# A change to a kernel

A Trainium2 kernel in raw Bass. Each change is traced through the code before it is run; then its result is given, and at the end why.

## The inputs

From the reference program:

~~~python
D_MODEL = 1024
BATCH = 1
SEQ = 512
DEPTH = 2
EPS = 1e-6
MLSTM_HEADS = 4
MLSTM_HEAD_DIM = 128
MLSTM_WIDTH = MLSTM_HEADS * MLSTM_HEAD_DIM
MLSTM_CHUNK = 128
CONV_GROUPS = 4
CONV_CH = D_MODEL // 2
CONV_K = 3
IN0_WIDTH = 4 * MLSTM_WIDTH + 2 * MLSTM_HEADS + 3 * CONV_CH
MIX0_WIDTH = MLSTM_WIDTH + CONV_CH
SB_HEADS = 16
SB_HEAD_DIM = D_MODEL // SB_HEADS
SB_BLOCK = 128
PEER_HEADS = 8
PEER_NKEYS = 128
PEER_EXPERTS = PEER_NKEYS * PEER_NKEYS
PEER_QDIM = 256
PEER_HALF = PEER_QDIM // 2
PEER_TOPK = 16
PEER_TOKEN_BLOCK = 128
kernel_name = "hybrid_mlstm_conv_stickbreak_peer"
_drawn_inputs = setup_inputs
def setup_inputs(seed: int = 0) -> dict:
    key = jax.random.key(seed)
    ks = iter(jax.random.split(key, 40))
    nrm = lambda shape, s: jax.random.normal(next(ks), shape, jnp.float32) * s
    gain = lambda n: 1.0 + 0.02 * jax.random.normal(next(ks), (n,), jnp.float32)
    D = D_MODEL
    inp = {}
    inp["x"] = nrm((BATCH, SEQ, D), 1.0)
    inp["c"] = nrm((BATCH, D), 1.0)
    inp["l0_ada_w"] = nrm((D, 6 * D), 0.2 * D ** -0.5)
    inp["l0_ada_b"] = nrm((6 * D,), 0.01)
    inp["l0_norm_mix"] = gain(D)
    inp["l0_w_in"] = nrm((D, IN0_WIDTH), D ** -0.5)
    inp["l0_b_igate"] = nrm((MLSTM_HEADS,), 0.5)
    inp["l0_b_fgate"] = jnp.linspace(3.0, 6.0, MLSTM_HEADS, dtype=jnp.float32) + nrm((MLSTM_HEADS,), 0.1)
    inp["l0_conv_w"] = nrm((CONV_K, CONV_CH), CONV_K ** -0.5)
    inp["l0_mlstm_norm"] = gain(MLSTM_WIDTH)
    inp["l0_w_out"] = nrm((MIX0_WIDTH, D), MIX0_WIDTH ** -0.5)
    inp["l0_norm_ffn"] = gain(D)
    inp["l0_peer_wq"] = nrm((D, PEER_HEADS * PEER_QDIM), D ** -0.5)
    inp["l0_peer_k1"] = nrm((PEER_NKEYS, PEER_HALF), PEER_HALF ** -0.5)
    inp["l0_peer_k2"] = nrm((PEER_NKEYS, PEER_HALF), PEER_HALF ** -0.5)
    inp["l0_peer_u"] = nrm((PEER_EXPERTS, D), D ** -0.5)
    inp["l0_peer_v"] = nrm((PEER_EXPERTS, D), PEER_HEADS ** -0.5)
    inp["l1_ada_w"] = nrm((D, 6 * D), 0.2 * D ** -0.5)
    inp["l1_ada_b"] = nrm((6 * D,), 0.01)
    inp["l1_norm_mix"] = gain(D)
    inp["l1_w_qkv"] = nrm((D, 3 * D), D ** -0.5)
    inp["l1_q_norm"] = gain(SB_HEAD_DIM)
    inp["l1_k_norm"] = gain(SB_HEAD_DIM)
    inp["l1_w_out"] = nrm((D, D), D ** -0.5)
    inp["l1_norm_ffn"] = gain(D)
    inp["l1_peer_wq"] = nrm((D, PEER_HEADS * PEER_QDIM), D ** -0.5)
    inp["l1_peer_k1"] = nrm((PEER_NKEYS, PEER_HALF), PEER_HALF ** -0.5)
    inp["l1_peer_k2"] = nrm((PEER_NKEYS, PEER_HALF), PEER_HALF ** -0.5)
    inp["l1_peer_u"] = nrm((PEER_EXPERTS, D), D ** -0.5)
    inp["l1_peer_v"] = nrm((PEER_EXPERTS, D), PEER_HEADS ** -0.5)
    return inp
def setup_inputs(seed=0):
    import zlib
    import numpy as np
    out = dict(_drawn_inputs(seed))
    spreads = {}
    factors = {'l0_b_igate': 43.312,
     'l0_mlstm_norm': 2.868,
     'l1_ada_b': 2.75,
     'l1_norm_mix': 3.281,
     'l1_q_norm': 6.577,
     'l1_k_norm': 6.454,
     'l1_norm_ffn': 10.156}
    for name, (base, spread) in spreads.items():
        noise = np.random.default_rng([zlib.crc32(name.encode()), seed]).standard_normal(out[name].shape)
        drawn = base * np.exp(spread * noise) if base else spread * noise
        out[name] = __import__('jax').numpy.asarray(drawn.astype(out[name].dtype))
    for name, factor in factors.items():
        out[name] = (out[name] * factor).astype(out[name].dtype)
    return out
~~~

## The kernel

This version passes the check below. Parts that the changes do not touch are left out, as marked.

~~~python
from contextlib import ExitStack
import concourse.bass as bass
from concourse import mybir
F32 = mybir.dt.float32
F32R = mybir.dt.float32r
BF16 = mybir.dt.bfloat16
U32 = mybir.dt.uint32
ALU = mybir.AluOpType
ACT = mybir.ActivationFunctionType
AX_X = mybir.AxisListType.X
ds = bass.ds
P = 128
SEQ = 512
D = 1024
DC = D // P
# ... lines 16 to 65 left out
assert Z_AT < Z_HALF
# ... lines 67 to 75 left out
N_OUT = DC
N_WQ = 2 * PH
N_DENSE = 2 * NKEYS
N_QKV = 3 * DC
IN0 = 0
OUT0 = IN0 + N_IN
WQ0 = OUT0 + N_OUT
DENSE0 = WQ0 + N_WQ
QKV1 = DENSE0 + N_DENSE
OUT1 = QKV1 + N_QKV
WQ1 = OUT1 + N_OUT
DENSE1 = WQ1 + N_WQ
N_TILES = DENSE1 + N_DENSE
WQ = (WQ0, WQ1)
DENSE = (DENSE0, DENSE1)
OUTP = (OUT0, OUT1)
RING = 4
LEAD = 3
ADA = 6 * DC
def evacuators():
    dense = "a" * NKEYS + "n" * (NKEYS - DC) + "d" * DC
    layer = "d" * N_OUT + "a" * N_WQ + dense
    return "a" * N_IN + layer + "a" * N_QKV + layer
COUNTS = {"scores": N_WQ, "sc": N_WQ, "ranked": N_WQ, "gate_arg": 1, "gate_exp": 1, "ex": 3, "ex_tp": 3,
          "exT": 5, "hot": QUADS, "one": QUADS, "one_lo": QUADS, "gate_lo": 1, "g_mm": PAIRS_OF_TOKENS, "g_hi": PAIRS_OF_TOKENS, "g_out": PAIRS_OF_TOKENS, "stored0": 16 * PIECES * ((STORED + 1) // 2), "stored1": 16 * PIECES * (STORED // 2), "picked": 2,
          "h_rows": 1, "u_row": 16 * PICKS // U_ROWS, "v_row": 16 * PICKS // V_ROWS, "dotted": PICKS, "z_gel": 2,
          "added": PICKS, "acc": DENSE_C - 1, "y_rows": 2 * DENSE_C, "turned": DC,
          "gel_stored": 16 * (NKEYS // 4 - 1), "unit0": 16 * NKEYS // UNIT - 16, "unit1": 16 * NKEYS // UNIT, "product": NKEYS, "a_hi": NKEYS,
          "acted": NKEYS}
NORMS = ("n0", "f0", "n1", "f1")
HALVED = ("f0", "f1")
HALF = SEQ // 2
HALF_CH = CH // 2
NORM_COUNTS = {"sq": DC, "acc": DC, "var": 1, "std": 1, "root": 1, "rstd": 1, "y": DC, "hi": DC, "lo": DC}
BY_VECTOR = {"n0": 0, "n1": DC // 2}
SHIFT = {"n0": (0, 0), "f0": (0, 3 * DC), "n1": (1, 0), "f1": (1, 3 * DC)}
def counted(layer):
    return {name: n * layer for name, n in COUNTS.items()}
def normed(tag, name):
    def count(t):
        if t in HALVED:
            return DC + 2 if name in ("sq", "acc") else 2 * NORM_COUNTS[name]
        return NORM_COUNTS[name]
    return sum(count(t) for t in NORMS[:NORMS.index(tag)])
LOW_ROW = 32
KEY_AT = [sum(SEQ - n * P for n in range(j + 1, CH)) for j in range(CH)]
KEPT_KEYS = sum(SEQ - n * P for n in range(CH))
# ... lines 123 to 138 stand in the diff
DOTS_AHEAD = 3
LATE_ROWS = 4
EVAC = evacuators()
assert len(EVAC) == N_TILES
def emptied(kind, t):
    return EVAC[:t + 1].count(kind)
def build(nc, stream, x_t, c, ada, ada_b, gains, gate_b, conv_w, mnorm, keys, qk_norm, u0, v0, u1, v1, out_t):
    ctx = ExitStack()
    base = -(-nc.sbuf_base // 64) * 64
    limit = nc.sbuf_usable_end
    place = [base]
    def sb(name, shape, dt=F32):
        size = mybir.dt.size(dt)
        for n in shape[1:]:
            size *= n
        t = nc.alloc_sbuf_tensor_at(name, shape, dt, offset=place[0])
        place[0] += -(-size // 64) * 64
        assert place[0] <= limit, (name, place[0], limit)
        return t
    ident = sb("ident", [P, P])
    identb = sb("identb", [P, P], BF16)
    ones = sb("ones", [P, P])
    mean = sb("mean", [P, 1])
    root_mean = sb("root_mean", [P, CH])
    halfones = sb("halfones", [P, P])
    negtri = sb("negtri", [P, P])
    masked = sb("masked", [P, P], BF16)
    causal = sb("causal", [P, P])
    rowsel_at = place[0]
    rowsel = sb("rowsel", [LOW_ROW + HEADS, HEADS, P], F32R)
    iota = sb("iota", [P, P])
    mod = sb("mod", [P, 2, ADA])
    adab = sb("adab", [P, 2, ADA])
    gain = sb("gain", [P, 4, DC])
    scol = sb("scol", [P, 4, DC])
    g1p = sb("g1p", [P, 4, DC])
    gateb = sb("gateb", [HEADS, 2])
    convw = sb("convw", [P, HEADS, 3])
    mnormc = sb("mnormc", [P, HEADS])
    qkn = sb("qkn", [P, 2])
    keysT = sb("keysT", [P, 2, 2, NKEYS])
    cvec = sb("cvec", [P, D])
    adacol = sb("adacol", [P, 2])
    gain_b = sb("gain_b", [P, DC])
    grant = sb("grant", [P, 1])
# ... lines 184 to 204 left out
    assert place[0] <= limit
# ... lines 206 to 228 left out
    assert place[0] <= arena + 82 * KB
# ... lines 230 to 241 left out
    assert place[0] <= temp_at + 3 * HEADS * SEQ * 4
# ... lines 243 to 252 left out
    assert place[0] <= arena + 64 * KB
# ... lines 254 to 259 left out
    assert place[0] >= arena + 80 * KB
# ... lines 261 to 271 left out
    ada_out = sb("ada_out", [P, ADA_SPARE, D])
    place[0] = arena + 64 * KB
    ada_mid = sb("ada_mid", [P, ADA_SPARE, D])
# ... lines 275 to 296 left out
    assert place[0] <= limit - 4 * SEQ * 4
# ... lines 298 to 309 left out
    assert place[0] <= limit - 4 * DENSE_T * 4 - (limit % 64)
# ... lines 311 to 323 left out
    assert place[0] <= ranked_end
# ... lines 325 to 344 left out
    def S(name):
        if name not in sems:
            sems[name] = ctx.enter_context(nc.semaphore(name))
        return sems[name]
# ... lines 349 to 366 left out
    def _(sp_):
        def load(i, s):
            sp_.dma_start(raw[:, s, :], stream[ds(i * RING + s, 1), :, :].rearrange("a p n -> p (a n)")
                          ).then_inc(landed[s], 16)
        def load_x(q):
            rows = slice(2 * q, 2 * q + 2)
            sp_.dma_start(xT[:, rows, :], x_t[:, rows, :]).then_inc(S(f"x_landed{q}"), 16)
        def load_first_ada(k):
            sp_.dma_start(ada_first[:, k, :, :], ada[0:2 * DC].rearrange("(s k) p n -> k p s n", s=2)[k]
                          ).then_inc(S(f"ada_part{k}"), 16)
        sp_.dma_start(cvec[:], c.partition_broadcast(P)).then_inc(S("c_landed"), 16)
        load_first_ada(0)
        load_x(0)
        load_x(1)
        load_first_ada(1)
        load_x(2)
        load_x(3)
        load(0, 0)
        load(0, 1)
        load_first_ada(2)
        load(0, 2)
        load(0, 3)
        for k in range(3, DC):
            load_first_ada(k)
        def load_after(t, off=0):
            sp_.wait_ge(split_lo, t - RING + 1 + off)
            sp_.dma_start(raw[:, t % RING, :], stream[ds(t + off, 1), :, :].rearrange("a p n -> p (a n)")
                          ).then_inc(landed[t % RING], 16)
        def loads(first, end):
            rounds = (end - first) // RING
            if rounds:
                with sp_.Fori(0, rounds) as i:
                    for t in range(first, first + RING):
                        load_after(t, i * RING)
            for t in range(first + rounds * RING, end):
                load_after(t)
        def load_unit(layer, u):
            past = counted(layer)
            if u >= 2:
                sp_.wait_ge(S("acted"), past["acted"] + UNIT * (u - 1))
            own = ds((u * UNIT - KEPT) % NKEYS, UNIT)
            sp_.dma_start(gates[:, u % 2, :, :, :], g_dram[layer].rearrange("b p e t -> p b e t")[
                :, :, own, :]).then_inc(S(f"unit{u % 2}"), 16)
            if u * UNIT >= KEPT:
                if u == 2:
                    for s in range(4):
                        sp_.wait_ge(S(f"gel_stored{s}"), past["gel_stored"] + 16 * (NKEYS // 4 - 1))
                sp_.dma_start(gin[:, u % 2, :, :], gel_dram[layer].rearrange("e p t -> p e t")[
                    :, own, :]).then_inc(S(f"unit{u % 2}"), 16)
        def stack_head(h):
            m, own = h // 2, slice(HD * (h % 2), HD * (h % 2) + HD)
# ... lines 418 to 424 stand in the diff
                for half, x in enumerate(pair):
                    rows = slice(HD * half, HD * half + HD)
                    sp_.dma_start(stacks[h % 2][rows, n, :].bitcast(F32), x[own, :].bitcast(F32)
                                  ).then_inc(S(f"stacked{h % 2}"), 16)
        done = RING
        for layer in range(2):
            past, v0_ = counted(layer), DENSE[layer] + NKEYS
            if layer:
                for h in range(2):
                    loads(done, QKV1 + STACK_FROM[h])
                    stack_head(h)
                    done = QKV1 + STACK_FROM[h]
                loads(done, OUT1 + LEAD + RING)
                for h in range(2, SB_HEADS):
                    stack_head(h)
                done = OUT1 + LEAD + RING
            loads(done, DENSE[layer] + FIRST_UNIT_AT + UNIT_LEAD)
            for s in range(2):
                sp_.wait_ge(S(f"stored{s}"), past[f"stored{s}"] + 16 * PIECES * ((STORED + 1 - s) // 2))
            for s in range(4):
                sp_.wait_ge(S(f"gel_stored{s}"), past["gel_stored"] + 16 * (2 * UNIT // 4))
            for u in range(2):
                load_unit(layer, u)
            for t in range(DENSE[layer] + FIRST_UNIT_AT + UNIT_LEAD, v0_ + NKEYS):
                u, r = divmod(t - v0_ + 1, UNIT)
                if r == 0 and 2 <= u < NKEYS // UNIT:
                    load_unit(layer, u)
                load_after(t)
            done = v0_ + NKEYS
        sp_.wait_ge(S("out_stored"), 16 * DC)
    @block.gpsimd
    def _(pool):
        def link(ins, n=[0]):
            n[0] += 1
            ins.then_inc(S("pool_link"), 1)
            pool.wait_ge(S("pool_link"), n[0])
        for dst, src in ((adab, ada_b), (gain, gains), (gateb, gate_b), (convw, conv_w), (mnormc, mnorm),
                         (keysT, keys), (qkn, qk_norm)):
            pool.dma_start(dst[:], src).then_inc(S("small_landed"), 16)
        pool.memset(mean[:], 1.0 / D).then_inc(S("mean_ready"), 1)
        pool.memset(eps[:], EPS)
        for t, v in ((ident, 0.0), (identb, 0.0), (ones, 1.0), (halfones, 1.0), (negtri, -1.0),
                     (masked, MASKED), (causal, 1.0)):
            pool.memset(t[:], v)
# ... lines 469 to 473 left out
        link(pool.affine_select(out=sel, in_=sel, compare_op=ALU.not_equal, fill=1.0, base=0,
                                pattern=[[-1, HEADS], [0, P]], channel_multiplier=1))
# ... lines 476 to 565 left out
    def _(act):
# ... lines 567 to 573 left out
        def link(ins, n=[0]):
            n[0] += 1
            ins.then_inc(S("act_link"), 1)
            act.wait_ge(S("act_link"), n[0])
# ... lines 578 to 581 left out
        def ada_load(n):
            b = n % 4
            wait(act, S("ada_used"), n - 3)
            act.dma_start((ada_w, ada_more)[b // 2][:, b % 2, :], ada[2 * DC + n]).then_inc(S(f"ada{b}"), 16)
        def v_ada_load(i):
            act.wait_ge(S("ada_used"), 4 * DC + V_COL + max(i - 1, 0))
            act.dma_start(ada_w[:, i % 2, :], ada[6 * DC + V_COL + i]).then_inc(S(f"ada{i % 2}"), 16)
        def spare_load(tile, col, first, i):
            if i >= ADA_SPARE:
                act.wait_ge(S("ada_used"), 4 * DC + col + i - ADA_SPARE + 1)
            b = (first + i) % ADA_SPARE
            act.dma_start(tile[:, b, :], ada[6 * DC + col + i]).then_inc(S(f"ada_part{b}"), 16)
# ... lines 594 to 605 left out
        def norm(tag):
# ... lines 607 to 609 left out
            for k in range(DC):
                act.wait_ge(S("norm_y"), normed(tag, "y") + k + 1)
                act.activation(h_hi[:, k, :], hw[:, k, :], ACT.Identity, bias=mod[:, l, part + k:part + k + 1]
# ... lines 613 to 635 left out
        def head_work(h, step, beside=None):
# ... lines 637 to 642 left out
            elif step == 2:
# ... lines 644 to 651 left out
            elif step == 3:
# ... lines 653 to 657 left out
        for m in range(N_IN):
# ... lines 659 to 671 left out
            elif which == 0:
                act.activation(qT[:, k, :], b[:], ACT.Copy, scale=float(P) ** -0.5).then_inc(e, 1)
            elif which == 6:
# ... lines 675 to 692 left out
                ada_load(2 * (m - ADA_FROM) + 5)
            if HEADS_FROM <= m < N_IN - 1:
                head_work(*divmod(m - HEADS_FROM, 4), beside=t + 1 + LEAD if m == N_IN - 2 else None)
        def mixed(h):
            act.wait_ge(S("mix"), h + 1)
            act.activation(h_hi[:, h, :], qT[:, h, :], ACT.Copy).then_inc(S("mix_hi"), 1)
        for k in range(1, HEADS):
            conv_high(k)
        high(OUT0 + LEAD)
        for h in range(HEADS - 1):
            mixed(h)
        head_work(HEADS - 1, 3)
        mixed(HEADS - 1)
        def half_square(layer, m, half):
            own, tag = slice(half * HALF, half * HALF + HALF), f"f{layer}"
            if half == 0:
                act.wait_ge(S("x_half"), 2 * layer + m - DC + 3)
            else:
                act.wait_ge(emptied_sem["d"], emptied("d", OUTP[layer] + m))
            act.wait_ge(S("norm_acc"), normed(tag, "acc") + m - 1)
            act.activation(sq[:, m % 2, own], xT[:, m, own], ACT.Square).then_inc(S("norm_sq"), 1)
        def half_root(layer, half):
            own, tag = slice(half * HALF_CH, half * HALF_CH + HALF_CH), f"f{layer}"
            act.wait_ge(S("norm_var"), normed(tag, "var") + half + 1)
            act.activation(root_mean[:, own], root_mean[:, own], ACT.Sqrt).then_inc(S("norm_std"), 1)
        def half_highs(layer, half):
            own, tag = slice(half * HALF, half * HALF + HALF), f"f{layer}"
            l, part = SHIFT[tag]
            for k in range(DC):
                act.wait_ge(S("norm_y"), normed(tag, "y") + half * DC + k + 1)
                act.activation(h_hi[:, k, own], hw[:, k, own], ACT.Identity, bias=mod[:, l, part + k:part + k + 1]
                               ).then_inc(S("norm_hi"), 1)
        def projected_out(layer):
            for m in range(N_OUT):
                t = OUTP[layer] + m
                if m == N_OUT - 2:
                    high(t + LEAD)
                    half_square(layer, m, 0)
                    half_square(layer, m + 1, 0)
                    half_square(layer, m, 1)
                    half_root(layer, 0)
                    high(t + 1 + LEAD)
                    half_square(layer, m + 1, 1)
                    break
# ... lines 737 to 749 stand in the diff
            half_root(layer, 1)
            half_highs(layer, 1)
            def scores_out(m):
                act.wait_ge(S("scores"), past["scores"] + m + 1)
                act.activation(sc[:, m, :, :], misc[m % 2][:].rearrange("p (c n) -> p c n", c=CH),
                               ACT.Copy).then_inc(S("sc"), 1)
            for m in range(N_WQ):
                t = WQ[layer] + m
                high(t + LEAD)
                act.wait_ge(tile_done, t + 1)
                wait(act, S("scores"), past["scores"] + m - 1)
                act.activation(qs[:, m % 2, :], bank[t % RING][:], ACT.Copy
                               ).then_inc(emptied_sem["a"], 1)
                if m:
                    scores_out(m - 1)
            scores_out(N_WQ - 1)
            t0 = DENSE[layer]
            stored = [S(f"gel_stored{s}") for s in range(4)]
            def u_tile(n, off=0, pairs=()):
                t, s = t0 + n, n % 4
                high(t + LEAD, off)
                for p in pairs:
                    gates_high(p)
                act.wait_ge(tile_done, t + 1 + off)
                wait(act, stored[s], past["gel_stored"] + 16 * (n // 4) + off * 4)
                act.activation(gel[:, s, :], bank[t % 2][:, 0:DENSE_T], ACT.Gelu).then_inc(emptied_sem["a"], 1)
                if n < NKEYS - KEPT:
                    act.wait_ge(emptied_sem["a"], emptied("a", t) + off)
                    act.dma_start(gel_dram[layer][ds(n + off, 1)].rearrange("a p t -> p (a t)"), gel[:, s, :]
                                  ).then_inc(stored[s], 16)
                for p in pairs:
                    if p % 2 and p // 2 + 2 < QUADS:
                        low_planes(p // 2 + 2)
            for n in range(4):
                u_tile(n)
            first = 16
            with act.Fori(0, (first - 4) // 4) as i:
                for n in range(4, 8):
                    u_tile(n, i * 4)
            for n in range(first, first + 4):
                u_tile(n)
            act.wait_ge(S("gate_arg"), past["gate_arg"] + 1)
            act.activation(ex[:, 2, :, :], ex[:, 2, :, :], ACT.Exp).then_inc(S("gate_exp"), 1)
            for n in range(first + 4, U_EARLY):
# ... lines 794 to 842 left out
            for v in range(NKEYS):
# ... lines 844 to 851 left out
                if layer == 0 and v % 7 == 0 and v // 7 < V_DOTS:
# ... lines 853 to 865 left out
        peer(0)
        norm("n1")
        act.preload_act_table_set("natural_log_exp_and_others")
        act.activation(negtri_r[:], negtri[:], ACT.Copy)
        act.activation(negones_r[:], ones[:], ACT.Copy, scale=-1.0).then_inc(S("neg"), 1)
        act.activation(half_r[:], halfones[:], ACT.Copy).then_inc(S("half_r"), 1)
        def root(m):
            act.wait_ge(S("qk_ss"), m + 1)
            act.activation(qrs[:], misc[2 + m % 2][:], ACT.Ln, bias=eps[:], scale=1.0 / HD).then_inc(S("qk_ln"), 1)
            act.wait_ge(S("qk_ln"), m + 1)
            act.activation(qrs[:], qrs[:], ACT.Exp, scale=-0.5).then_inc(S("qk_rstd"), 1)
        def v_out(k):
            act.wait_ge(S("av_tp"), k + 1)
            act.activation(av[:, :, k * P:(k + 1) * P], misc[0][:].rearrange("p (c n) -> p c n", c=CH),
                           ACT.Copy).then_inc(S("av_out"), 1)
        def sticks(h, groups):
            for g in groups:
                own = GROUP_KEYS[g]
                act.wait_ge(S("z_abs"), GROUPS * h + g + 1)
                zs = sp[:, h % 2, own]
                act.activation(zs, zs, ACT.Exp, scale=-1.0).then_inc(S("z_exp"), 1)
                act.wait_ge(S("z_exp"), GROUPS * h + g + 1)
                act.activation(zs, zs, ACT.Ln, bias=1.0).then_inc(S("z_ln"), 1)
        for m in range(N_QKV):
            t = QKV1 + m
            high(t + LEAD)
            if m == HEAD_AT[0] + 1:
                sticks(0, range(GROUPS))
            if m == HEAD_AT[1] + 1:
                sticks(1, range(GROUPS - 1))
            act.wait_ge(tile_done, t + 1)
            if m < 2 * DC:
                wait(act, S("qk_done"), m - 1)
                act.activation(qsq[:, m % 2, :], bank[t % RING][:], ACT.Square)
                act.activation(qsq_hi[:, m % 2, :], bank[t % RING][:], ACT.Square)
                act.activation(qf[:, m % 2, :], bank[t % RING][:], ACT.Copy
                               ).then_inc(emptied_sem["a"], 1)
            else:
                if m < 2 * DC + 2:
                    act.wait_ge(S("qk_done"), m - 1)
                wait(act, S("av_tp"), m - 2 * DC - 1)
                act.activation(qf[:, m % 2, :], bank[t % RING][:], ACT.Copy
                               ).then_inc(emptied_sem["a"], 1)
            if 1 <= m <= 2 * DC:
# ... lines 910 to 917 stand in the diff
            wait(act, S("att_out"), h - 1)
            for g, own in enumerate(GROUP_KEYS):
                act.wait_ge(S("logw"), GROUPS * h + g + 1)
                act.activation(att[:, h % 2, own], zgroup(h, g), ACT.Exp).then_inc(S("att"), 1)
        def mixed(h):
            o = HD * (h % 2)
            act.wait_ge(S("att_out"), h + 1)
            act.activation(h_hi[o:o + HD, h // 2, :], obank(h)[o:o + HD, :], ACT.Copy
                           ).then_inc(S("o_hi"), 1)
        for h in range(SB_HEADS):
            if h >= 2:
                sticks(h, range(GROUPS))
            if h >= 1:
                weights(h - 1)
            if h >= 2:
                mixed(h - 2)
        weights(SB_HEADS - 1)
        mixed(SB_HEADS - 2)
        mixed(SB_HEADS - 1)
        projected_out(1)
        peer(1)
        for m in range(DC):
            act.wait_ge(emptied_sem["d"], emptied("d", N_TILES - 1) - DC + m + 1)
            act.dma_start(out_t[:, m, :], xT[:, m, :]).then_inc(S("out_stored"), 16)
    @block.tensor
    def _(pe):
        def tile(t, hi, lo, off=0, ready=None, width=SEQ, more=None):
            b = bank[t % RING]
            pe.wait_ge(split_lo, t + 1 + off)
            if t >= RING:
                k = EVAC[t - RING]
                pe.wait_ge(emptied_sem[k], emptied(k, t - RING) + off)
            for k in range(DC):
                if ready:
                    ready(k)
                wh = w_hi[:, t % RING, k * P:(k + 1) * P]
                wl = w_lo[:, t % RING, k * P:(k + 1) * P]
                out = b[:, 0:width]
                pe.matmul(out, wh, hi(k), start=(k == 0), stop=False)
                pe.matmul(out, wh, lo(k), start=False, stop=False)
                mm = pe.matmul(out, wl, hi(k), start=False, stop=(k == DC - 1))
            if more:
                mm = more(b)
            mm.then_inc(tile_done, 1)
# ... lines 962 to 1041 left out
        def ends_and_first(layer):
            tag, ends, t0 = f"f{layer}", OUTP[layer] + N_OUT - 2, WQ[layer]
# ... lines 1044 to 1134 left out
        def head_work(h, step):
# ... lines 1136 to 1149 left out
            elif step == 1:
# ... lines 1151 to 1160 left out
            elif step == 2:
# ... lines 1162 to 1194 left out
        for m in range(N_IN):
            if m == 0:
                in_tiles()
            elif m >= RING:
# ... lines 1199 to 1245 left out
        for m in range(OUT_FIRST, N_OUT - 2):
            h_tile(OUT0 + m)
        def peer(layer):
# ... lines 1249 to 1256 left out
            for m in range(N_WQ):
                if m == 0:
                    ends_and_first(layer)
                elif m >= 2:
# ... lines 1261 to 1326 left out
        def logits(h, blocks=(3, 2, 1, 0)):
            q, k_hi, k_lo_ = (stacks[h % 2][:, n, :] for n in range(3))
            pe.wait_ge(S(f"stacked{h % 2}"), STACKED * (h // 2 + 1))
            for j in blocks:
# ... lines 1331 to 1340 left out
                elif j < 2:
                    pe.matmul(zq(h, j, j)[:, 0:P], identb[:], masked[:], start=False, stop=True,
                              skip_group_check=True).then_inc(S("z"), 1)
        for m in range(N_QKV):
            if m == 0:
                first_tiles("n1", QKV1)
            elif m >= 2:
# ... lines 1348 to 1398 left out
        for m in range(N_OUT - 2):
# ... lines 1400 to 1402 left out
    def _(dve):
        links = [0]
        def link(ins):
            links[0] += 1
            ins.then_inc(S("dve_link"), 1)
            dve.wait_ge(S("dve_link"), links[0])
        def ada_dot(row, dst):
            dve.tensor_tensor_reduce(row, row, cvec[:], 1.0, 0.0, ALU.mult, ALU.add, dst).then_inc(S("ada_used"), 1)
        def v_mod_dot(i):
            dve.wait_ge(S(f"ada{i % 2}"), 16 * (DC + i // 2 + 1))
            ada_dot(ada_w[:, i % 2, :], mod[:, 1, V_COL + i:V_COL + i + 1])
        def spare_dot(tile, col, r):
            b = r % ADA_SPARE
            dve.wait_ge(S(f"ada_part{b}"), 16 * (r // ADA_SPARE + 2))
            dve.tensor_tensor_reduce(tile[:, b, :], tile[:, b, :], cvec[:], 1.0, 0.0, ALU.mult, ALU.add,
                                     mod[:, 1, col:col + 1]).then_inc(S("ada_used"), 1)
        def biased(first, end):
            return dve.tensor_tensor(mod[:, 1, first:end], mod[:, 1, first:end], adab[:, 1, first:end], ALU.add)
        def columns(n, l, part):
            return dve.scalar_tensor_tensor(out=scol[:, n, :], in0=mod[:, l, part + DC:part + 2 * DC], scalar=1.0,
                                     in1=gain[:, n, :], op0=ALU.add, op1=ALU.mult)
# ... lines 1424 to 1444 left out
        def norm(tag, n):
# ... lines 1446 to 1449 left out
            for k in range(DC):
                dve.wait_ge(S("norm_y"), normed(tag, "y") + k + 1)
                dve.wait_ge(S("norm_hi"), normed(tag, "hi") + k + 1)
                dve.scalar_tensor_tensor(out=h_lo[:, k, :], in0=hw[:, k, :], scalar=mod[:, l, part + k:part + k + 1],
                                         in1=h_hi[:, k, :].bitcast(F32), op0=ALU.add, op1=ALU.subtract
                                         ).then_inc(S("norm_lo"), 1)
        def x_update(t, m, n, off=0, width=SEQ):
# ... lines 1457 to 1460 left out
            dve.scalar_tensor_tensor(out=x, in0=bank[t % RING][:, 0:width], scalar=g1p[:, n, m:m + 1],
                                     in1=x, op0=ALU.mult, op1=ALU.add
                                     ).then_inc(emptied_sem["d"], 1)
        def first_dots(k):
            dve.wait_ge(S(f"ada_part{k}"), 16)
            for n in range(2):
                last = dve.tensor_tensor_reduce(ada_first[:, k, n, :], ada_first[:, k, n, :], cvec[:], 1.0, 0.0,
                                                ALU.mult, ALU.add, mod[:, 0, n * DC + k:n * DC + k + 1])
            link(last)
        def first_columns(k):
            dve.scalar_tensor_tensor(out=scol[:, 0, k:k + 1], in0=mod[:, 0, DC + k:DC + k + 1],
                                     scalar=gain[:, 0, k:k + 1], in1=gain_b[:, k:k + 1], op0=ALU.mult, op1=ALU.add)
            link(dve.tensor_tensor(mod[:, 0, k:k + 1], mod[:, 0, k:k + 1], adab[:, 0, k:k + 1], ALU.add))
# ... lines 1474 to 1477 left out
        link(dve.scalar_tensor_tensor(out=gain_b[:], in0=adab[:, 0, DC:2 * DC], scalar=1.0, in1=gain[:, 0, :],
                                      op0=ALU.add, op1=ALU.mult))
# ... lines 1480 to 1487 left out
        def first_low(k):
            dve.wait_ge(S("norm_hi"), normed("n0", "hi") + k + 1)
            dve.scalar_tensor_tensor(out=h_lo[:, k, :], in0=hw[:, k, :], scalar=mod[:, 0, k:k + 1],
# ... lines 1491 to 1512 left out
        link(dve.scalar_tensor_tensor(out=scanb[:, 0, :, H:], in0=lf[:], scalar=0.0, in1=t1[:],
                                      op0=ALU.min, op1=ALU.subtract))
# ... lines 1515 to 1533 left out
        def first_ada(n):
            b = n % 4
            dve.wait_ge(S(f"ada{b}"), 16 * (n // 4 + 1))
            ada_dot((ada_w, ada_more)[b // 2][:, b % 2, :], mod[:, 0, 2 * DC + n:2 * DC + n + 1])
# ... lines 1538 to 1557 left out
        def head_work(h, step):
# ... lines 1559 to 1574 left out
            elif step == 1:
# ... lines 1576 to 1587 left out
            elif step == 2:
# ... lines 1589 to 1642 left out
        dve.wait_ge(S("ada_used"), 4 * DC)
        link(dve.tensor_tensor(mod[:, 0, 2 * DC:], mod[:, 0, 2 * DC:], adab[:, 0, 2 * DC:], ALU.add))
        columns(1, 0, 3 * DC)
        dve.tensor_scalar(g1p[:, 0, :], mod[:, 0, 2 * DC:3 * DC], 1.0, None, ALU.add)
        link(dve.tensor_scalar(g1p[:, 1, :], mod[:, 0, 5 * DC:6 * DC], 1.0, None, ALU.add))
        def half_update(layer, m, half):
            own, t = slice(half * HALF, half * HALF + HALF), OUTP[layer] + m
            if half == 0:
                dve.wait_ge(S("half_done"), 2 * layer + m - DC + 3)
            else:
                dve.wait_ge(tile_done, t + 1)
            if emptied("d", t) > DC:
                dve.wait_ge(emptied_sem["d"], emptied("d", t) - DC)
            b = misc[m - DC + 4] if half else bank[t % RING]
            dve.scalar_tensor_tensor(out=xT[:, m, own], in0=b[:, own], scalar=g1p[:, 2 * layer, m:m + 1],
                                     in1=xT[:, m, own], op0=ALU.mult, op1=ALU.add
                                     ).then_inc(emptied_sem["d"] if half else S("x_half"), 1)
        def half_add(layer, half):
            own = slice(half * HALF, half * HALF + HALF)
            tag = f"f{layer}"
            dve.wait_ge(S("norm_sq"), normed(tag, "sq") + DC - 1 + 2 * half)
            dve.wait_ge(S("norm_acc"), normed(tag, "acc") + DC - 2 + 2 * half)
            dve.tensor_tensor(acc[:, own], acc[:, own], sq[:, 0, own], ALU.add).then_inc(S("norm_acc"), 1)
        def half_mean(layer, half):
            own = slice(half * HALF_CH, half * HALF_CH + HALF_CH)
            dve.wait_ge(S("norm_acc"), normed(f"f{layer}", "acc") + DC + 2 * half)
            dve.tensor_scalar(root_mean[:, own], misc[0][:, own], EPS, None, ALU.add).then_inc(S("norm_var"), 1)
        def half_root(layer, half):
            own = slice(half * HALF_CH, half * HALF_CH + HALF_CH)
            dve.wait_ge(S("norm_std"), normed(f"f{layer}", "std") + half + 1)
            dve.reciprocal(root_mean[:, own], root_mean[:, own]).then_inc(S("norm_root"), 1)
        def half_scaled(layer, half):
            own, tag = slice(half * HALF, half * HALF + HALF), f"f{layer}"
            dve.wait_ge(S("norm_rstd"), normed(tag, "rstd") + half + 1)
            for k in range(DC):
                dve.scalar_tensor_tensor(out=hw[:, k, own], in0=xT[:, k, own], scalar=scol[:, 2 * layer + 1, k:k + 1],
                                         in1=misc[1][:, own], op0=ALU.mult, op1=ALU.mult).then_inc(S("norm_y"), 1)
        def half_low(layer, half, k):
            own, tag = slice(half * HALF, half * HALF + HALF), f"f{layer}"
            l, part = SHIFT[tag]
            dve.wait_ge(S("norm_y"), normed(tag, "y") + half * DC + k + 1)
            dve.wait_ge(S("norm_hi"), normed(tag, "hi") + half * DC + k + 1)
            dve.scalar_tensor_tensor(out=h_lo[:, k, own], in0=hw[:, k, own], scalar=mod[:, l, part + k:part + k + 1],
                                     in1=h_hi[:, k, own].bitcast(F32), op0=ALU.add, op1=ALU.subtract
                                     ).then_inc(S("norm_lo"), 1)
        def output(layer):
            for m in range(N_OUT - 2):
# ... lines 1690 to 1703 stand in the diff
            half_update(layer, N_OUT - 2, 0)
            half_add(layer, 0)
            half_update(layer, N_OUT - 1, 0)
            half_update(layer, N_OUT - 2, 1)
# ... lines 1708 to 1713 stand in the diff
            half_scaled(layer, 0)
            half_mean(layer, 1)
            half_low(layer, 0, 0)
            half_root(layer, 1)
            for k in range(1, DC):
                half_low(layer, 0, k)
# ... lines 1720 to 1729 stand in the diff
                link(last)
            def top16(values, spare, v, i):
                r = range(CH)
                step([lambda c=c: dve.max(v(c)[:, 0:8], values(c)) for c in r])
                step([lambda c=c: dve.max_index(i(c)[:, 0:8], v(c)[:, 0:8], values(c)) for c in r] +
                     [lambda c=c: dve.match_replace(spare(c), v(c)[:, 0:8], values(c), LOWEST) for c in r])
                step([lambda c=c: dve.max(v(c)[:, 8:16], spare(c)) for c in r])
                return [lambda c=c: dve.max_index(i(c)[:, 8:16], v(c)[:, 8:16], spare(c)) for c in r]
            def rank(m):
                h, half = m // 2, m % 2
                dve.wait_ge(S("sc"), past["sc"] + m + 1)
                for ins in top16(lambda c: sc[:, m, c, :], lambda c: sc2[:, c, :],
                                 lambda c: v16[:, c, h, half, :], lambda c: i16[:, c, h, half, :]):
                    last = ins()
                last.then_inc(S("ranked"), 1)
                dve.wait_ge(S("ranked"), past["ranked"] + m + 1)
            def choose(h):
                at = 0
                for first, end, w in PAIRS:
                    n = end - first
                    last = dve.tensor_tensor(
                        cand[:, :, at:at + n * w].rearrange("p c (a b) -> p c a b", a=n),
                        v16[:, :, h, 0, first:end].unsqueeze(3).to_broadcast([P, CH, n, w]),
                        v16[:, :, h, 1, 0:w].unsqueeze(2).to_broadcast([P, CH, n, w]), ALU.add)
                    at += n * w
                link(last)
                step(top16(lambda c: cand[:, c, :], lambda c: cand2[:, c, :],
                           lambda c: topv[:, c, h, :], lambda c: topi[:, c, h, :]))
            for m in range(N_WQ):
                rank(m)
                if m % 2:
                    choose(m // 2)
            dve.tensor_tensor(ex[:, 2, :, :, :], topv[:], topv[:, :, :, 0:1].to_broadcast([P, CH, PH, TOPK]),
                              ALU.subtract).then_inc(S("gate_arg"), 1)
            at_pair = topi[:].rearrange("p c h k -> p (c h k)")
            ranks = [P, CH * PH, TOPK]
            dve.memset(fifteen[:], TOPK - 1)
            dve.tensor_copy(posf[:, 0], at_pair)
            dve.tensor_copy(i16f[:], i16[:].rearrange("p c h n k -> p (c h) n k"))
            link(dve.tensor_scalar(pos[:, 0], at_pair, 4, None, ALU.logical_shift_right))
            link(dve.tensor_tensor(pos[:, 0], fifteen[:], pos[:, 0], ALU.logical_shift_right))
            dve.tensor_copy(i16d[:, :, :, 0:1], i16f[:, :, :, 0:1])
            dve.tensor_tensor(i16d[:, :, :, 1:], i16f[:, :, :, 1:], i16f[:, :, :, 0:TOPK - 1], ALU.subtract)
            link(dve.tensor_tensor(pos[:, 1], at_pair, pos[:, 0], ALU.bitwise_and))
# ... lines 1774 to 1884 left out
            for v in range(NKEYS):
                if v + LOW_AHEAD < NKEYS:
                    low(DENSE[layer] + NKEYS + v + LOW_AHEAD)
                if v + V_AHEAD < NKEYS:
                    product(v + V_AHEAD)
                if dot_beside(v) is not None:
                    dot(dot_beside(v))
                add_row(v)
                if v + V_AHEAD < NKEYS:
                    a_low(v + V_AHEAD)
                if layer == 0 and v % 7 == 2 and v // 7 < V_DOTS:
                    v_mod_dot(v // 7)
            def summed(c):
                if c < DENSE_C - 1:
                    dve.wait_ge(S("acc"), past["acc"] + c + 1)
                else:
                    dve.wait_ge(tile_done, DENSE[layer] + 2 * NKEYS)
            for c in range(DENSE_C):
                summed(c)
                dve.tensor_copy(y_rows[:, c, SEQ:], sums[c][1][:]).then_inc(S("y_rows"), 1)
            for k in range(DC):
                t = DENSE[layer] + 2 * NKEYS - DC + k
                dve.wait_ge(S("turned"), past["turned"] + k + 1)
                dve.wait_ge(emptied_sem["d"], emptied("d", t) - DC)
                dve.scalar_tensor_tensor(out=xT[:, k, :], in0=misc[k % 4][:],
                                         scalar=g1p[:, 2 * layer + 1, k:k + 1], in1=xT[:, k, :], op0=ALU.mult,
                                         op1=ALU.add).then_inc(emptied_sem["d"], 1)
                if layer == 0 and 0 < k <= BY_VECTOR["n1"]:
                    add_square("n1", k - 1)
        output(0)
        peer(0)
        dve.wait_ge(S("ada_used"), 4 * DC + 2 * DC)
        link(biased(0, 2 * DC))
        link(columns(2, 1, 0))
        root("n1")
        norm("n1", 2)
        def square_low(m):
            dve.wait_ge(emptied_sem["a"], emptied("a", QKV1 + m))
            dve.tensor_tensor(qsq_lo[:], qsq[:, m % 2, :], qsq_hi[:, m % 2, :].bitcast(F32),
                              ALU.subtract).then_inc(S("qsq_lo"), 1)
        square_low(0)
        for m in range(2 * DC):
            dve.wait_ge(S("qk_ss"), m + 1)
            if m + 1 < 2 * DC:
                square_low(m + 1)
            dve.wait_ge(S("qk_rstd"), m + 1)
            which, k = divmod(m, DC)
# ... lines 1932 to 1943 stand in the diff
                dve.wait_ge(S("z"), GROUPS * h + g + 1)
                dve.tensor_scalar(sp[:, h % 2, own].bitcast(U32), zgroup(h, g).bitcast(U32),
                                  NO_SIGN, None, ALU.bitwise_and).then_inc(S("z_abs"), 1)
        def sticks(h):
            for g, own in enumerate(GROUP_KEYS):
                dve.wait_ge(S("z_ln"), GROUPS * h + g + 1)
                dve.scalar_tensor_tensor(out=sp[:, h % 2, own], in0=zgroup(h, g), scalar=0.0,
                                         in1=sp[:, h % 2, own], op0=ALU.max, op1=ALU.add
                                         ).then_inc(S("sp"), 1)
        def stick_lows(h):
            for g, own in enumerate(GROUP_KEYS):
                dve.wait_ge(S("sp_hi"), GROUPS * h + g + 1)
                dve.tensor_tensor(sp_lo[:, own], sp[:, h % 2, own], sp_hi[:, own].bitcast(F32),
                                  ALU.subtract).then_inc(S("sp_lo"), 1)
        def mixed_low(h):
            o = HD * (h % 2)
            dve.wait_ge(S("o_hi"), h + 1)
            dve.tensor_tensor(h_lo[o:o + HD, h // 2, :], obank(h)[o:o + HD, :],
                              h_hi[o:o + HD, h // 2, :].bitcast(F32), ALU.subtract).then_inc(S("o_lo"), 1)
        for h in range(SB_HEADS):
            sizes(h)
            if h >= 3:
                mixed_low(h - 3)
            sticks(h)
            stick_lows(h)
        for h in range(SB_HEADS - 3, SB_HEADS):
            mixed_low(h)
        output(1)
        peer(1)
    ctx.close()
def kernel(**inputs):
    import numpy as np
    import concourse.bacc as bacc
    from concourse.bass_utils import run_bass_kernel_spmd as run
    a = {k: np.asarray(v) for k, v in inputs.items()}
    def tiles(w):
        return w.reshape(DC, P, -1, P).transpose(2, 1, 0, 3).reshape(-1, P, D)
    def expert_tiles(u, v):
        ut = u.reshape(P, NKEYS, DC, P).transpose(1, 3, 2, 0).reshape(NKEYS, P, D)
        vt = np.roll(v.reshape(P, NKEYS, D).transpose(1, 0, 2), KEPT, 0)
        return [ut, vt]
    def col(v, n=D):
        return v.reshape(n // P, P).T
    w_in = a["l0_w_in"]
    W = HEADS * P
# ... lines 1989 to 1996 left out
    data = {
# ... lines 1998 to 2000 left out
        "ada": np.concatenate([a[f"l{l}_ada_w"].T.reshape(ADA, P, D) for l in range(2)]),
        "ada_b": np.stack([col(a[f"l{l}_ada_b"], ADA * P) for l in range(2)], 1),
# ... lines 2003 to 2017 left out
~~~

## The check

Each version is built for the chip and then run in the instruction-level simulator with its race detector on. The run must end, and the outputs must be finite and agree with the reference within bounds. A version can fail by a data race, a semaphore race, a deadlock, NaN or inf, wrong values, a read of memory that it has not written, or a refusal by the build. The simulator fills memory that was never written with NaN and refuses most reads of bytes that still belong to an earlier tile.

## Change 1, to the kernel above

~~~diff
--- before.py
+++ after.py
@@ -123,16 +123,19 @@
 STACKED = 6 * 16
 STACK_FROM = (21, 24)
 HEAD_AT = (20, 22)
-DOTS_FROM = 2
+def dots_of(m):
+    if 2 <= m < 8:
+        return range(m - 2, m - 1)
+    return range(2 * m - 10, 2 * m - 8) if 8 <= m < 17 else range(0)
 def from_key(j):
     return slice(KEY_AT[j], KEY_AT[j] + SEQ - j * P)
 GROUPS = 3
 GROUP_OF = (2, 1, 0, 0)
 GROUP_KEYS = (slice(0, from_key(2).stop), from_key(1), from_key(0))
-OUT_DOTS, V_DOTS, QKV_DOTS = 6, 18, 12
+OUT_DOTS, V_DOTS, QKV_DOTS = 6, 18, 24
 V_COL = OUT_DOTS
 QKV_COL = V_COL + V_DOTS
-OUT1_COL = QKV_COL + QKV_DOTS
+assert QKV_COL + QKV_DOTS == ADA
 N_ADA = 10 * DC
 ADA_SPARE = 4
 OUT_FIRST = 3
@@ -418,7 +421,7 @@
             sp_.wait_ge(S("qk_lo"), 2 * m + 2)
             wait(sp_, S("z"), GROUPS * (h - 1))
             if h == 1:
-                sp_.wait_ge(S("ada_used"), 4 * DC + OUT1_COL)
+                sp_.wait_ge(S("ada_used"), N_ADA)
             sides = ((qk_hi[:, m % 2, 0, :], q_lo[:, m, :]), (qk_hi[:, m % 2, 1, :], qk_hi[:, m % 2, 1, :]),
                      (k_lo[:, m, :], k_lo[:, m, :]))
             for n, pair in enumerate(sides):
@@ -737,13 +740,12 @@
                 if m or layer:
                     high(t + LEAD)
                 square(f"f{layer}", m, (emptied_sem["d"], emptied("d", t)))
-                if m == 0:
+                if layer == 0 and m == 0:
                     for i in range(ADA_SPARE):
-                        spare_load(ada_out, (0, OUT1_COL)[layer], (0, OUT_DOTS + QKV_DOTS)[layer], i)
-                elif layer == 0 and m == 3 or layer and m < 5:
-                    for i in range(2):
-                        spare_load(ada_out, (0, OUT1_COL)[layer], (0, OUT_DOTS + QKV_DOTS)[layer],
-                                   ADA_SPARE + i + (2 * m - 2 if layer else 0))
+                        spare_load(ada_out, 0, 0, i)
+                elif layer == 0 and m == 3:
+                    for i in range(ADA_SPARE, OUT_DOTS):
+                        spare_load(ada_out, 0, 0, i)
         def peer(layer):
             past = counted(layer)
             half_highs(layer, 0)
@@ -910,8 +912,8 @@
                 root(m - 1)
             if m > 2 * DC:
                 v_out(m - 2 * DC - 1)
-            if DOTS_FROM <= m < DOTS_FROM + QKV_DOTS:
-                spare_load(ada_mid, QKV_COL, OUT_DOTS, m - DOTS_FROM)
+            for i in dots_of(m):
+                spare_load(ada_mid, QKV_COL, OUT_DOTS, i)
         sticks(1, range(GROUPS - 1, GROUPS))
         v_out(DC - 1)
         def weights(h):
@@ -1690,14 +1692,7 @@
                 x_update(OUTP[layer] + m, m, 2 * layer)
                 if m:
                     add_square(f"f{layer}", m - 1)
-                if layer and m == 5:
-                    dve.wait_ge(S("ada_used"), 4 * DC + 5 * DC)
-                    link(biased(OUT1_COL, 5 * DC))
-                    columns(3, 1, 3 * DC)
-                if layer and 1 <= m < N_OUT - 2:
-                    for n in range((0, 0, 2, 4, 7, 10)[m], (0, 2, 4, 7, 10, 12)[m]):
-                        spare_dot(ada_out, OUT1_COL + n, OUT_DOTS + QKV_DOTS + n)
-                elif layer == 0 and 3 <= m < N_OUT - 2:
+                if layer == 0 and 3 <= m < N_OUT - 3:
                     for n in (2 * m - 6, 2 * m - 5):
                         spare_dot(ada_out, n, n)
             add_square(f"f{layer}", N_OUT - 3)
@@ -1708,6 +1703,9 @@
             half_mean(layer, 0)
             half_add(layer, 1)
             half_root(layer, 0)
+            if layer == 0:
+                for n in range(OUT_DOTS - 2, OUT_DOTS):
+                    spare_dot(ada_out, n, n)
             half_update(layer, N_OUT - 1, 1)
         def peer(layer):
             past = counted(layer)
@@ -1720,10 +1718,6 @@
             half_scaled(layer, 1)
             for k in range(DC):
                 half_low(layer, 1, k)
-            if layer:
-                dve.wait_ge(S("ada_used"), N_ADA)
-                link(biased(5 * DC, 6 * DC))
-                dve.tensor_scalar(g1p[:, 3, :], mod[:, 1, 5 * DC:6 * DC], 1.0, None, ALU.add)
             def step(instructions):
                 for ins in instructions:
                     last = ins()
@@ -1932,12 +1926,15 @@
             dve.scalar_tensor_tensor(out=(aq, ak)[which][:, k, :], in0=qf[:, m % 2, :],
                                      scalar=qkn[:, which:which + 1], in1=qrs[:], op0=ALU.mult, op1=ALU.mult
                                      ).then_inc(S("qk_done"), 1)
-            if 0 <= m - DOTS_FROM - 1 < QKV_DOTS:
-                i = m - DOTS_FROM - 1
+            for i in dots_of(m - 1):
                 spare_dot(ada_mid, QKV_COL + i, OUT_DOTS + i)
-        dve.wait_ge(S("ada_used"), 4 * DC + OUT1_COL)
-        link(biased(2 * DC, OUT1_COL))
+        for i in dots_of(2 * DC):
+            spare_dot(ada_mid, QKV_COL + i, OUT_DOTS + i)
+        dve.wait_ge(S("ada_used"), N_ADA)
+        link(biased(2 * DC, 6 * DC))
+        columns(3, 1, 3 * DC)
         dve.tensor_scalar(g1p[:, 2, :], mod[:, 1, 2 * DC:3 * DC], 1.0, None, ALU.add)
+        dve.tensor_scalar(g1p[:, 3, :], mod[:, 1, 5 * DC:6 * DC], 1.0, None, ALU.add)
         def sizes(h):
             wait(dve, S("sp_lo"), GROUPS * (h - 1))
             for g, own in enumerate(GROUP_KEYS):
~~~

### Trace

1. The hunks, in order.
 - Constants: `DOTS_FROM` becomes `dots_of(m)`, `QKV_DOTS` goes 12 to 24, `OUT1_COL` goes, an assert arrives.
 - SP `stack_head(1)`: its `ada_used` threshold.
 - Act `projected_out`: layer 1 loads into `ada_out` go.
 - Act QKV loop: loads into `ada_mid` follow `dots_of(m)`.
 - DVE `output`: layer 1 dots, `biased` and `columns(3, ...)` go; layer 0 dots stop at m=4.
 - DVE, after `half_root(layer, 0)`: layer 0 dots 4 and 5.
 - DVE `peer`: a wait, a `biased` and `g1p[:, 3, :]` go.
 - DVE QKV loop and its tail: dots by `dots_of(m - 1)`, then `dots_of(2 * DC)`, a wait, one wide `biased`, `columns(3, ...)`, `g1p[:, 3, :]`.

2. Constants. For m=2..7, `dots_of` gives the single values 0..5. m=8 gives 6,7; m=12 gives 14,15; m=16 gives 22,23; m=17 is empty. That is 6+18=24 indices, each once. `QKV_COL` = 6+18 = 24, and 24+24 = 48 = `ADA`, so the assert holds. Columns 0..5, 6..23 and 24..47 cover layer 1. `N_ADA` = 80 = 32+48, the exact total of dots.

3. Do slot and semaphore numbers agree? `spare_load` uses b=(6+i)%4; `spare_dot` with r=6+i uses r%4, the same tile `ada_mid` and column 24+i. The wait is `16 * (r // ADA_SPARE + 2)`. Each `ada_part` gets 16 from `load_first_ada`. i=0: r=6, slot 2, wait 48, after the first load, r=2 and r=6: 48. i=12: r=18, slot 2, wait 96: first, r=2,6,10,14,18, six loads. i=23: r=29, slot 1, wait 144: first plus r=1,5,...,29, nine loads. All match.

4. Can a load overwrite a slot still being read? For i>=4, Act waits for `ada_used` >= 32+24+i-3, the count once dot i-4 is done. DVE performs dots in ascending order, so the threshold names exactly that dot. It also keeps two loads on one `ada_part` from being in flight together, the case the Trainium skill warns of on its DMA page.

5. Does this tighter schedule deadlock? At Act m=9, loads 8,9 need dots 4,5. Dot 5 is in `dots_of(7)`, run by DVE at iteration 8, which needs `qk_rstd` 9, from `root(8)`. Act issues `root(m - 1)` before the loads in the same trip, so m=9 has issued it. Iteration 8 also runs `square_low(9)`, which needs Act's evacuation of m=9, issued earlier still. Dot 5's load left at m=7. For general m>=10, loads 2m-10 and 2m-9 need dots 2m-14 and 2m-13, which are `dots_of(m-2)`, run at iteration m-1 after `root(m-1)`. m=16 needs dots 18,19 at iteration 15, released by `root(15)`; the guard `1 <= m <= 2 * DC` admits m=16. No cycle; Act merely runs ahead of DVE by less than before.

6. The tail: iteration 15 does 20,21; `dots_of(16)` does 22,23 after the loop. Their loads are issued by Act at m=16, and nothing in that trip awaits the tail. Act at m=21 waits on `z_abs` from `sizes(0)`, which follows the tail on DVE, long after those loads.

7. SP at `stack_head(1)` waits for 80. By then it has issued tiles to `QKV1 + 24`. Act m=16 calls `high` for m=19, so dots 22,23 do not depend on loads behind SP's wait.

8. `ada_mid` now lives longer. Who else writes arena+64 KB to +80 KB? Previously the last dot preceded `qk_done` 16; now dots 20..23 follow it. `av` is written by Act from m=17, gated on `av_tp` and `qk_done`, not on `ada_used`. The place of `av` is in left-out lines, so an overlap cannot be shown. `sp` is written only by `sizes`, after DVE's own wait for 80; `sp_hi`, `sp_lo` and `att` descend from it. Stack slot 1 has its raised gate. The printed consumers tied to this space by a wait are covered.

9. Are the modulations ready? `biased(16, 48)` runs after the wait for 80 and is linked, so `columns(3, 1, 24)` reads finished columns 32..39, and the `g1p` rows read 16..23 and 40..47. That removes the old split biasing; is any column biased twice? `biased(0, 16)` earlier and `biased(16, 48)` now: once each. `gain` and `adab` are loaded at the start.

10. Later readers: `scol[:, 3]` in `half_scaled(1, ...)`, `g1p[:, 2]` in `x_update` and `half_update`, `g1p[:, 3]` at the end of `peer(1)`, and `mod[:, 1, 24 + k]` on Act as bias and on DVE in `half_low`. The Vector page of the Trainium skill says an unwaited same-engine read-after-write can be stale. Here DVE's later signalled results (`z_abs`, `sp`, `sp_lo`) are waited for through other engines, and DVE itself waits on `z_ln` and `sp_hi`, descended from its own later work. Act's bias read comes after `norm_y`.

11. Layer 0 `output`: m=3 does dots 0,1 and m=4 does 2,3; m=5 is now excluded. Dots 4,5 come after `half_root(0, 0)`. Act's loads 4,5 at m=3 wait for `ada_used` 33 and 34, met by dots 0,1 in DVE's m=3, as their values require. Waits: r=4 slot 0 at 48, matching three increments; r=5 likewise.

12. Does moving dots 4,5 stall or clash? Act's last `half_square` waits for `half_update(0, 7, 1)`, just behind the dots; the dots need only a load issued long before. Act's next printed writes of `h_hi` wait on `norm_y`, raised by `half_scaled` after the dots. Pool writes in that window, and the address of `ada_out`, are left out. `v_ada_load` and `biased(0, 2DC)` wait for counts above 38 or equal, so the later dots are included.

13. Removed layer 1 blocks: their loads, dots and waits go together; no printed wait needs an `ada_used` above 80, and none needs an `ada_part` value above what the remaining loads give. The removed `link` in `peer` guarded only `g1p[:, 3]`. `OUT1_COL` and `DOTS_FROM` have no printed use left.

14. Weighing: counts, slots and columns close, and no cycle appears. The riskiest new access is dots 20..23 on `ada_mid` after `qk_done` 16; the raised `sp_.wait_ge(S("ada_used"), N_ADA)` and DVE's `dve.wait_ge(S("ada_used"), N_ADA)` before `sizes` close it for the printed users. A residual doubt is a left-out overlap with `av` or `ada_out`. The forecast is a pass.

Verdict before the run: it passes the check (chance of passing: 80 in 100).

### Result

The version deadlocked.

~~~text
DeadlockException: Deadlock detected!
simulate(): machine quiescent with 18 timeline(s) still parked — deadlock:
  core 0 I-19948: parked on SemWait { wait: SyncWait { sync_type: semaphore, id: 107, ant_name: Some("emptied_a"), wait_mode: sem_ge_imm, wait_value: Some(195), wait_reg: None }, receive_overhead_ns: 12 }
  core 0 I-2592: parked on SemWait { wait: SyncWait { sync_type: semaphore, id: 104, ant_name: Some("split_hi"), wait_mode: sem_ge_reg, wait_value: None, wait_reg: Some("Pool_tmp_2589") }, receive_overhead_ns: 35 }
  core 0 I-31912: parked on SemWait { wait: SyncWait { sync_type: semaphore, id: 134, ant_name: Some("ada_used"), wait_mode: sem_ge_imm, wait_value: Some(80), wait_reg: None }, receive_overhead_ns: 7 }
[cut]
~~~

## Trying a fix

One visible wait in the cut message is for `ada_used` 80; the waits for 80 are DVE's tail and SP's `stack_head(1)`. DVE's loop has `m` 0 to 15 and calls `dots_of(m - 1)`, so it ends at `dots_of(14)`, dots 18 and 19. The new tail calls only `dots_of(16)`, dots 22 and 23. Dots 20 and 21 are loaded by Act at m=15 but never run. The count ends at 32 + 6 + 18 + 22 = 78. SP then never loads tile `QKV1 + 24`, which Act's `high` at m=21 needs; the waits on `emptied_a` 195 and `split_hi` are likely consequences. The repair must supply both dots, since columns 44 and 45 are needed too. Lowering 80 would leave them unwritten. The tail keeps dots ascending, one trip behind their loads.

~~~diff
--- before.py
+++ after.py
@@ -1929,5 +1929,5 @@
             for i in dots_of(m - 1):
                 spare_dot(ada_mid, QKV_COL + i, OUT_DOTS + i)
-        for i in dots_of(2 * DC):
+        for i in range(dots_of(2 * DC - 1).start, dots_of(2 * DC).stop):
             spare_dot(ada_mid, QKV_COL + i, OUT_DOTS + i)
         dve.wait_ge(S("ada_used"), N_ADA)
~~~

The tail now runs dots 20 to 23, so `ada_used` reaches 32 + 6 + 18 + 24 = 80 and both waits open. Loads 22 and 23 wait only for dots 18 and 19, so no new cycle arises. Slots 2, 3, 0 and 1 reach 128, 128, 144 and 144, as the dots require. The remaining risk is a left-out overlap of `ada_mid` with a tile such as `av`, written while these late dots run, which the deadlock could have hidden. A pass is likelier. Chance of passing: 80 in 100.

The patched version passed the check.

The pass confirms that the two missing dots were the fault; the patched version was not run on a chip. The patch cures it: `range(20, 24)` computes every remaining column, and both waits for 80 stay. It gives up no part of the change; the only waits it adds are the two on `ada_part` inside the added `spare_dot` calls, which loads 20 and 21 satisfy. The pass also shows no race over `ada_mid` in the simulator, but where `av` lies is still not printed. No other printed place needs mending.

## Why change 1 failed

The deciding rule is arithmetic from the code: a wait for at least a count above the sum of all increments never passes. A chip would hang too (not run). Before the change the last dot of this loop, i=11, ran at m=14, inside the loop, so the lag of one trip needed no tail, and the waits asked for no more than the dots gave.

The trace in hindsight. Step 6 went wrong: "iteration 15 does 20,21; `dots_of(16)` does 22,23 after the loop." It assumed that loop and tail together cover everything, without evaluating `dots_of(m - 1)` at m=15. Step 5 had it right, "m=16 needs dots 18,19 at iteration 15", so the two steps contradicted each other and the trace did not notice.

Step 2 counted 24 indices over m=2..16, which holds for Act's loads, but took the total as "the exact total of dots"; the DVE side skips argument 15. Steps 9 and 14 then relied on the wait for 80 passing. Steps 8 and 14 also name the wrong dots: in the failing version dots 18, 19, 22 and 23 follow `qk_done` 16, not 20..23; in the patched version dots 18 to 23 do. Step 8 is also wrong that "`sp` is written only by `sizes`": `sticks` on Act and on DVE write it too, but only after `sizes` has signalled `z_abs`, so those writes still come after the wait for 80.

Listing the DVE arguments, -1 to 14 and then 16, against Act's 0 to 23, empty from 17 on, would have shown the gap before the run.

To carry over. When a producer loop and a lagged consumer loop share an index function, list the arguments each evaluates at its last trips and in the tail, and sum the consumer's increments separately against the final wait.
